# A change to a kernel

A Trainium2 kernel in Tile. Each change is traced through the code before it is run; then its result is given, and at the end why.

## The inputs

From the reference program:

~~~python
D_MODEL = 1024
BATCH = 1
SEQ = 2048
DEPTH = 1
MLA_HEADS = 8
Q_LORA_RANK = 256
KV_LORA_RANK = 256
QK_NOPE_DIM = 64
QK_ROPE_DIM = 32
V_HEAD_DIM = 64
ROPE_THETA = 10000.0
Q_BLOCK = 128
SWA_HEADS = 8
SWA_KV_HEADS = 2
SWA_HEAD_DIM = 64
WINDOW = 128
BAND_BLOCK = 128
MIX_WIDTH = MLA_HEADS * V_HEAD_DIM + SWA_HEADS * SWA_HEAD_DIM
IN_SPLITS = (Q_LORA_RANK, KV_LORA_RANK, QK_ROPE_DIM,
             SWA_HEADS * SWA_HEAD_DIM, SWA_KV_HEADS * SWA_HEAD_DIM, SWA_KV_HEADS * SWA_HEAD_DIM)
IN_WIDTH = sum(IN_SPLITS)
D_FF = 2816
CONV_WIDTH = 3
LN_EPS = 1e-5
RMS_EPS = 1e-6
DEEPNORM_ALPHA = (2.0 * DEPTH) ** 0.25
DEEPNORM_BETA = (8.0 * DEPTH) ** -0.25
NEG_BIG = -1e30
kernel_name = "hybrid_mla_swa_convffn_deepnorm"
_drawn_inputs = setup_inputs
def setup_inputs(seed: int = 0) -> dict:
    key = jax.random.key(seed)
    ks = jax.random.split(key, 20)
    f32 = jnp.float32
    def nrm(k, shape, scale):
        return jax.random.normal(k, shape, f32) * scale
    x = jax.random.normal(ks[0], (BATCH, SEQ, D_MODEL), f32)
    positions = jnp.broadcast_to(jnp.arange(SEQ, dtype=jnp.int32)[None, :], (BATCH, SEQ))
    return {
        "x": x,
        "positions": positions,
        "w_in": nrm(ks[1], (D_MODEL, IN_WIDTH), D_MODEL ** -0.5),
        "q_norm_g": 1.0 + nrm(ks[2], (Q_LORA_RANK,), 0.02),
        "w_q_b": nrm(ks[3], (Q_LORA_RANK, MLA_HEADS * (QK_NOPE_DIM + QK_ROPE_DIM)), Q_LORA_RANK ** -0.5),
        "kv_norm_g": 1.0 + nrm(ks[4], (KV_LORA_RANK,), 0.02),
        "w_kv_b": nrm(ks[5], (KV_LORA_RANK, MLA_HEADS * (QK_NOPE_DIM + V_HEAD_DIM)), KV_LORA_RANK ** -0.5),
        "swa_sinks": nrm(ks[6], (SWA_HEADS,), 0.5),
        "w_o": nrm(ks[7], (MIX_WIDTH, D_MODEL), MIX_WIDTH ** -0.5) * DEEPNORM_BETA,
        "ln1_g": 1.0 + nrm(ks[8], (D_MODEL,), 0.02),
        "ln1_b": nrm(ks[9], (D_MODEL,), 0.02),
        "w_up": nrm(ks[10], (D_MODEL, 2 * D_FF), D_MODEL ** -0.5),
        "conv_w": nrm(ks[11], (CONV_WIDTH, 1, 2 * D_FF), CONV_WIDTH ** -0.5),
        "conv_b": nrm(ks[12], (2 * D_FF,), 0.02),
        "w_down": nrm(ks[13], (D_FF, D_MODEL), D_FF ** -0.5) * DEEPNORM_BETA,
        "ln2_g": 1.0 + nrm(ks[14], (D_MODEL,), 0.02),
        "ln2_b": nrm(ks[15], (D_MODEL,), 0.02),
    }
def setup_inputs(seed=0):
    import zlib
    import numpy as np
    out = dict(_drawn_inputs(seed))
    spreads = {}
    factors = {'q_norm_g': 8.0,
     'kv_norm_g': 8.0,
     'swa_sinks': 21.689,
     'ln1_g': 2.852,
     'ln1_b': 2.734,
     'conv_b': 6.418,
     'ln2_g': 8.252,
     'ln2_b': 8.231}
    for name, (base, spread) in spreads.items():
        noise = np.random.default_rng([zlib.crc32(name.encode()), seed]).standard_normal(out[name].shape)
        drawn = base * np.exp(spread * noise) if base else spread * noise
        out[name] = __import__('jax').numpy.asarray(drawn.astype(out[name].dtype))
    for name, factor in factors.items():
        out[name] = (out[name] * factor).astype(out[name].dtype)
    return out
~~~

## The kernel

This version passes the check below. Parts that the changes do not touch are left out, as marked.

~~~python
import math
from contextlib import ExitStack
import numpy as np
import concourse.bacc as bacc
import concourse.bass as bass
import concourse.tile as tile
from concourse import mybir
from concourse.bass_utils import run_bass_kernel_spmd
from concourse.masks import make_identity
F32 = mybir.dt.float32
F32R = mybir.dt.float32r
I32 = mybir.dt.int32
AF = mybir.ActivationFunctionType
ALU = mybir.AluOpType
AX = mybir.AxisListType
PSUM = bass.MemoryType.PSUM
DRAM = bass.MemoryType.DRAM
P = 128
S = 2048
D = 1024
NT = S // P
KD = D // P
RQ = 256
RKV = 256
H = 8
NOPE = 64
ROPE = 32
HR = ROPE // 2
DQ = NOPE + ROPE
DV = 64
SH = 8
SKV = 2
SD = 64
W = 128
DFF = 2816
NF = DFF // P
W_IN = 1312
ALPHA = 2.0 ** 0.25
LN_EPS = 1e-5
RMS_EPS = 1e-6
MASKED = 2.56e32
def c12(v):
    m, e = math.frexp(v)
    return math.ldexp(round(m * 4096.0), e - 12)
class Kern:
    def __init__(self, tc, a, out):
        self.tc, self.nc, self.a, self.out = tc, tc.nc, a, out
    def rsqrt(self, pool, v, n, tag):
        nc = self.nc
        y = pool.tile([P, n], F32, name=tag + "y")
        nc.gpsimd.tensor_tensor(y, v, self.mhalf[:, 0:1].to_broadcast([P, n]) if n > 1 else self.mhalf[:, 0:1], op=ALU.pow)
        t = pool.tile([P, n], F32, name=tag + "t")
        nc.vector.tensor_mul(t, y, y)
        nc.vector.tensor_mul(t, t, v)
        nc.vector.tensor_scalar(t, t, -0.5, 1.5, op0=ALU.mult, op1=ALU.add)
        nc.vector.tensor_mul(y, y, t)
        return y
    def mm3(self, out, n, lhs, rhs):
        nc = self.nc
        for k in range(n):
            for i, (l, r) in enumerate(((0, 0), (0, 1), (1, 0))):
                nc.tensor.matmul(out, lhsT=lhs(k, l), rhs=rhs(k, r),
                                 start=(k == 0 and i == 0), stop=(k == n - 1 and i == 2))
    def consts(self, pool):
        nc = self.nc
        self.ident = pool.tile([P, P], F32, name="ident")
        make_identity(nc, self.ident)
        self.mhalf = pool.tile([P, 1], F32, name="mhalf")
        nc.gpsimd.memset(self.mhalf, -0.5)
    def positions(self, pool, tmp, ps):
        nc, a = self.nc, self.a
        pos_c = tmp.tile([NT, P], I32, name="pos_c")
        nc.sync.dma_start(out=pos_c, in_=a["positions"].rearrange("b (t p) -> (b t) p", p=P))
        part = tmp.tile([NT, 2, P], I32, name="pos_part")
        nc.vector.tensor_single_scalar(part[:, 0], pos_c, 16, op=ALU.arith_shift_right)
        nc.vector.tensor_single_scalar(part[:, 1], pos_c, 0xFFFF, op=ALU.bitwise_and)
        partf = tmp.tile([NT, 2, P], F32, name="pos_partf")
        nc.vector.tensor_copy(partf, part)
        pp = ps.tile([P, 512], F32, name="T")
        for i in range(2):
            nc.tensor.transpose(out=pp[:, i * NT:(i + 1) * NT], in_=partf[:, i], identity=self.ident[0:NT, 0:NT])
        self.pcol = pool.tile([P, 2, NT], F32, name="pcol")
# ... lines 83 to 85 left out
        invt = tmp.tile([P, HR], F32, name="invt")
        for f in range(HR):
            nc.gpsimd.memset(invt[:, f:f + 1], float(inv[f]))
        pos = tmp.tile([P, NT], F32, name="posf")
        nc.vector.scalar_tensor_tensor(pos, self.pcol[:, 0], 65536.0, self.pcol[:, 1], op0=ALU.mult, op1=ALU.add)
        sh = [P, NT, HR]
        ang = tmp.tile(sh, F32, name="ang")
# ... lines 93 to 96 left out
        for _ in range(4):
# ... lines 98 to 100 left out
        kh = tmp.tile(sh, F32, name="kh")
        nc.vector.tensor_scalar(kh, ang, 1.0 / (two_pi * 4096.0), magic, op0=ALU.mult, op1=ALU.add)
        nc.vector.tensor_scalar(kh, kh, magic, 4096.0, op0=ALU.subtract, op1=ALU.mult)
        r = tmp.tile(sh, F32, name="angr")
# ... lines 105 to 107 left out
        kl = tmp.tile(sh, F32, name="kl")
# ... lines 109 to 118 left out
        self.sin = pool.tile(sh, F32, name="sin")
        nc.scalar.activation(self.sin, r, AF.Sin)
        ra = tmp.tile(sh, F32, name="ra")
        stt(ra, r, -1.0, r, op0=ALU.mult, op1=ALU.max)
        nc.vector.tensor_scalar(ra, ra, -1.0, math.pi / 2, op0=ALU.mult, op1=ALU.add)
        self.cos = pool.tile(sh, F32, name="cos")
        nc.scalar.activation(self.cos, ra, AF.Sin)
    def phase1(self):
        nc, tc, a = self.nc, self.tc, self.a
        with ExitStack() as st:
            pool = lambda name, bufs, **k: st.enter_context(tc.tile_pool(name=name, bufs=bufs, **k))
# ... lines 130 to 135 left out
            wi = [cst.tile([P, KD, W_IN], F32R, name=f"wi{i}") for i in range(2)]
            wsrc = w_in.rearrange("(k p) c -> p k c", p=P)
            wq = [cst.tile([P, 2, H * DQ], F32R, name=f"wq{i}") for i in range(2)]
            wkv = [cst.tile([P, 2, H * 128], F32R, name=f"wkv{i}") for i in range(2)]
            gcol = cst.tile([P, 4], F32, name="gcol")
            sink = cst.tile([P, SH], F32, name="sink")
            sink8 = cst.tile([P, SH], F32, name="sink8")
            def split(hi, lo, src):
                nc.scalar.copy(hi, src)
                nc.vector.tensor_sub(lo, src, hi.bitcast(F32))
            xts = {}
            def load_x(n):
                xts[n] = io.tile([P, D], F32, name="x_nat", bufs=2)
                nc.sync.dma_start(out=xts[n], in_=x[0, n * P:(n + 1) * P, :])
            with tc.tile_pool(name="p1w", bufs=2) as wst, tc.tile_pool(name="p1pos", bufs=1) as tmp:
                load_x(0)
                for pi, (c0, n, d0) in enumerate(((0, 256, 0), (256, 256, 256), (544, 256, 512), (800, 256, 768),
                                                  (512, 32, 1024), (1056, 256, 1056))):
                    stg = wst.tile([P, KD, 256], F32, name="wstg")
# ... lines 155 to 160 left out
                g_t = wst.tile([4, P], F32, name="g_t", bufs=1)
                nc.scalar.dma_start(out=g_t[0:2], in_=a["q_norm_g"].rearrange("(k p) -> k p", p=P))
                nc.scalar.dma_start(out=g_t[2:4], in_=a["kv_norm_g"].rearrange("(k p) -> k p", p=P))
                gp = psT.tile([P, 512], F32, name="T")
                nc.tensor.transpose(out=gp[:, 0:4], in_=g_t, identity=self.ident[0:4, 0:4])
                nc.vector.tensor_copy(gcol, gp[:, 0:4])
                for nm, ws, g0, n in (("w_q_b", wq, 0, H * DQ), ("w_kv_b", wkv, 2, H * 128)):
                    stg = wst.tile([P, 2, 1024], F32, name="wstg")
# ... lines 169 to 177 left out
            kT = cst.tile([P, SKV, 6, P], F32R, name="kT")
            qTs, vSs = {}, {}
            def project(n):
# ... lines 181 to 184 left out
                for hf in range(2):
                    xTh.append([io.tile([P, 4, P], F32R, name=f"xT{i}", bufs=3) for i in range(2)])
                    t = psT.tile([P, 512], F32, name="T")
# ... lines 188 to 194 left out
                pc = psM.tile([P, 512], F32, name="M")
                self.mm3(pc, KD, xT, lambda k, i: wi[i][:, k, 0:512])
                pq = psM.tile([P, 512], F32, name="M")
                self.mm3(pq, KD, xT, lambda k, i: wi[i][:, k, 512:1024])
                pk = psM.tile([P, 512], F32, name="M")
                self.mm3(pk[:, 0:288], KD, xT, lambda k, i: wi[i][:, k, 1024:1312])
                cn = sm.tile([P, 512], F32, name="cn", bufs=1)
                ss = sm.tile([P, 2], F32, name="ss")
# ... lines 203 to 209 left out
                qs = sm.tile([P, 512], F32, name="qs", bufs=1)
                nc.scalar.copy(qs.rearrange("p (j g d) -> p g j d", j=4, g=2), pq.rearrange("p (g j d) -> p g j d", g=2, j=4))
                kk = sm.tile([P, 256], F32, name="kk", bufs=2)
                nc.scalar.copy(kk, pk[:, 32:288])
                rp = sm.tile([P, 9, 2, HR], F32, name="rp", bufs=1)
                nc.scalar.copy(rp[:, 8].rearrange("p i f -> p (i f)"), pk[:, 0:32])
                t = psT.tile([P, 512], F32, name="T")
                nc.tensor.transpose(out=t[:, 0:P], in_=kk[:, 0:P], identity=self.ident)
                khi = sm.tile([P, P], F32R, name="khi", bufs=1)
# ... lines 219 to 225 left out
                vS = sm.tile([P, SKV, 2, SD], F32R, name="vS", bufs=4)
# ... lines 227 to 230 left out
                qh = io.tile([P, SH, P], F32R, name="qh", bufs=2)
                ql = io.tile([P, 4, P], F32R, name="ql", bufs=2)
                t = psT.tile([P, 512], F32, name="T")
# ... lines 234 to 243 left out
                t = psT.tile([P, 512], F32, name="T")
                for j in range(4):
                    nc.tensor.transpose(out=t[:, j * P:(j + 1) * P], in_=cn[:, j * P:(j + 1) * P], identity=self.ident)
                cT = [sm.tile([P, 4, P], F32R, name=f"cT{i}", bufs=1) for i in range(2)]
# ... lines 248 to 250 left out
                nats = [big.tile([P, 4, 256], F32, name="nat", bufs=2) for _ in range(2)]
                for j in range(2):
                    q = psM.tile([P, 512], F32, name="M")
                    self.mm3(q[:, 0:384], 2, lambda k, i: cT[i][:, k], lambda k, i: wq[i][:, k, j * 384:(j + 1) * 384])
                    qv = q[:, 0:384].rearrange("p (h c) -> p h c", h=4)
                    nc.scalar.copy(nats[j][:, :, 0:NOPE], qv[:, :, 0:NOPE])
                    nc.vector.tensor_copy(rp[:, 4 * j:4 * j + 4].rearrange("p h i f -> p h (i f)"), qv[:, :, NOPE:DQ])
                for j in range(2):
                    kv = psM.tile([P, 512], F32, name="M")
                    self.mm3(kv, 2, lambda k, i: cT[i][:, 2 + k], lambda k, i: wkv[i][:, k, j * 512:(j + 1) * 512])
                    kvv = kv.rearrange("p (h i d) -> p h i d", h=4, i=2)
                    cp = nc.scalar.copy if j == 0 else nc.vector.tensor_copy
                    cp(nats[j][:, :, 96:160], kvv[:, :, 0])
                    cp(nats[j][:, :, 192:256], kvv[:, :, 1])
                sh = [P, 9, 2, HR]
                rc = sm.tile(sh, F32, name="rc", bufs=1)
                rs = sm.tile(sh, F32, name="rs", bufs=1)
                gt = nc.gpsimd.tensor_tensor
                r18 = lambda v: v.rearrange("p h i f -> p (h i) f")
                gt(r18(rc), r18(rp), self.cos[:, n:n + 1, :].to_broadcast([P, 18, HR]), op=ALU.mult)
                gt(r18(rs), r18(rp), self.sin[:, n:n + 1, :].to_broadcast([P, 18, HR]), op=ALU.mult)
                kr = sm.tile([P, 1, ROPE], F32, name="kr", bufs=2)
                gt(kr[:, :, 0:HR], rc[:, 8:9, 0], rs[:, 8:9, 1], op=ALU.subtract)
                gt(kr[:, :, HR:ROPE], rs[:, 8:9, 0], rc[:, 8:9, 1], op=ALU.add)
                for j in range(2):
                    hs = slice(4 * j, 4 * j + 4)
                    nat = nats[j]
                    gt(nat[:, :, NOPE:NOPE + HR], rc[:, hs, 0], rs[:, hs, 1], op=ALU.subtract)
                    gt(nat[:, :, NOPE + HR:DQ], rs[:, hs, 0], rc[:, hs, 1], op=ALU.add)
                    nc.gpsimd.tensor_copy(nat[:, :, 160:192], kr.to_broadcast([P, 4, ROPE]))
                    nc.sync.dma_start(out=self.qkv[hs, n * P:(n + 1) * P, :].rearrange("h t c -> t h c"), in_=nat)
            def window(n):
                qh, ql = qTs.pop(n)
                lo, hi = max(0, n - 1), min(NT, n + 2)
                nb = hi - lo
                nk = nb * P
                ks = slice(lo * P, hi * P)
                dist = sm.tile([P, 384], F32, name="dist", bufs=2)
                d = dist[:, 0:nk]
                pw = sm.tile([P, 2, 384], F32, name="pw", bufs=1)
                nc.sync.dma_start(out=pw[:, :, 0:nk], in_=self.prow[:, ks].unsqueeze(0).to_broadcast([P, 2, nk]))
                nc.vector.tensor_scalar(d, pw[:, 0, 0:nk], self.pcol[:, 0, n:n + 1], 65536.0, op0=ALU.subtract, op1=ALU.mult)
                nc.vector.scalar_tensor_tensor(d, pw[:, 1, 0:nk], self.pcol[:, 1, n:n + 1], d, op0=ALU.subtract, op1=ALU.add)
                nc.vector.scalar_tensor_tensor(d, d, -1.0, d, op0=ALU.mult, op1=ALU.max)
                if n > 0:
                    nc.gpsimd.affine_select(out=dist[:, 0:P], in_=dist[:, 0:P], pattern=[[1, P]], compare_op=ALU.is_ge,
                                            fill=MASKED, base=0, channel_multiplier=-1)
                if n < NT - 1:
                    nc.gpsimd.affine_select(out=dist[:, nk - P:nk], in_=dist[:, nk - P:nk], pattern=[[-1, P]],
                                            compare_op=ALU.is_ge, fill=MASKED, base=0, channel_multiplier=1)
                sl = slice(lo % 4, lo % 4 + nb)
                for g in range(SKV):
                    s = big.tile([P, 4, 384], F32, name="s", bufs=2)
                    mx = sm.tile([P, 4], F32, name="mx")
                    for j in range(4):
                        hq = g * 4 + j
                        r = slice(g * 64, g * 64 + 64)
                        sp = psS.tile([P, 512], F32, name="Sp")
                        nc.tensor.matmul(sp[:, 0:nk], lhsT=qh[:, hq], rhs=kT[:, g, sl], start=True, stop=False)
                        nc.tensor.matmul(sp[:, 0:nk], lhsT=ql[r, j], rhs=kT[r, g, sl], start=False, stop=True)
                        slope = 2.0 ** (-(g * 4 + j + 1))
                        nc.vector.scalar_tensor_tensor(s[:, j, 0:nk], d, -8.0 * slope, sp[:, 0:nk], op0=ALU.mult, op1=ALU.add)
                    nc.vector.reduce_max(mx, s[:, :, 0:nk], axis=AX.X)
                    hs = slice(g * 4, g * 4 + 4)
                    nm = sm.tile([P, 4], F32, name="nm")
                    nc.vector.tensor_max(nm, mx, sink8[:, hs])
                    nc.vector.tensor_scalar(nm, nm, -0.125, 1.0, op0=ALU.mult, op1=ALU.mult)
                    es = sm.tile([P, 4], F32, name="es")
                    nc.vector.tensor_add(es, sink[:, hs], nm)
                    nc.scalar.activation(es, es, AF.Exp)
                    sums = sm.tile([P, 4], F32, name="sums")
                    for j in range(4):
                        nc.scalar.activation(s[:, j, 0:nk], s[:, j, 0:nk], AF.Exp, bias=nm[:, j:j + 1], scale=0.125,
                                             accum_out=sums[:, j:j + 1])
                    nc.vector.tensor_add(sums, sums, es)
                    rec = sm.tile([P, 4], F32, name="rec")
                    nc.vector.reciprocal(rec, sums)
                    for j in range(4):
                        nc.gpsimd.tensor_scalar(s[:, j, 0:nk], s[:, j, 0:nk], rec[:, j:j + 1], 1.0, op0=ALU.mult, op1=ALU.mult)
                    ov = psM.tile([P, 512], F32, name="M")
                    for b in range(nb):
                        t = psT.tile([P, 512], F32, name="T")
                        for j in range(4):
                            nc.tensor.transpose(out=t[:, j * P:(j + 1) * P], in_=s[:, j, b * P:(b + 1) * P], identity=self.ident)
                        pT = [sm.tile([P, 512], F32R, name=f"pT{i}", bufs=2) for i in range(2)]
                        nc.scalar.copy(pT[0], t)
                        nc.vector.tensor_sub(pT[1], t, pT[0].bitcast(F32))
                        vb = vSs[lo + b][:, g].rearrange("p i d -> p (i d)")
                        for i in range(2):
                            nc.tensor.matmul(ov, lhsT=vb, rhs=pT[i], start=(b == 0 and i == 0), stop=(b == nb - 1 and i == 1))
                    up = sm.tile([64, 512], F32, name="ovu", bufs=1)
                    nc.scalar.copy(up, ov[64:128])
                    oT = sm.tile([64, 4, P], F32, name="oT", bufs=1)
                    nc.vector.tensor_add(oT.rearrange("p h t -> p (h t)"), ov[0:64], up)
                    r0 = H * DV + g * 256
                    nc.scalar.dma_start(out=self.mixT[r0:r0 + 256, n * P:(n + 1) * P].rearrange("(h d) t -> d h t", d=64), in_=oT)
            for n in range(NT):
                project(n)
                if n >= 1:
                    window(n - 1)
            window(NT - 1)
    def phase2(self):
        nc, tc = self.nc, self.tc
        scale = DQ ** -0.5
        CH = 512
        BPC = CH // P
        with ExitStack() as st:
            pool = lambda name, bufs, **k: st.enter_context(tc.tile_pool(name=name, bufs=bufs, **k))
            natp = pool("a_nat", 2)
            kp = pool("a_k", 2)
            vp = pool("a_v", 2)
            pp = pool("a_p", 3)
            ptp = pool("a_pt", 5)
            sm = pool("a_s", 4)
            psS = pool("aS", 2, space=PSUM)
            psT = pool("aT", 3, space=PSUM)
            psO = pool("aO", 1, space=PSUM)
            heads = {}
            def load_head(h):
                hd = heads[h] = {}
                hd["nat"] = [natp.tile([P, 4, 256], F32, name="nat2", bufs=5) for _ in range(4)]
                for c in range(4):
                    eng = nc.sync if c % 2 == 0 else nc.scalar
                    eng.dma_start(out=hd["nat"][c], in_=self.qkv[h, c * 512:(c + 1) * 512, :].rearrange("(t p) c -> p t c", p=P))
                hd["kT"] = [kp.tile([DQ, S], F32R, name=f"kT{i}") for i in range(2)]
                hd["qT"] = [[None, None] for _ in range(4)]
                hd["v"] = vp.tile([P, NT, 2, DV], F32R, name="v2")
            def prep(h, c):
                hd = heads[h]
                nat = hd["nat"][c]
                hd["qT"][c] = [kp.tile([DQ, 512], F32R, name=f"qT{i}", bufs=5) for i in range(2)]
                cs = slice(c * 512, (c + 1) * 512)
                for w in (1, 0):
                    t = psT.tile([P, 512], F32, name="T")
                    for j in range(4):
                        nc.tensor.transpose(out=t[0:DQ, j * P:(j + 1) * P], in_=nat[:, j, w * DQ:(w + 1) * DQ], identity=self.ident)
                    o = [v[:, cs] for v in hd["kT"]] if w else hd["qT"][c]
                    nc.scalar.copy(o[0], t[0:DQ])
                    nc.vector.tensor_sub(o[1], t[0:DQ], o[0].bitcast(F32))
                vs = hd["v"][:, c * 4:c * 4 + 4]
                nc.gpsimd.tensor_scalar(vs[:, :, 0], nat[:, :, 192:256], 1.0, 1.0, op0=ALU.mult, op1=ALU.mult)
                nc.gpsimd.tensor_tensor(vs[:, :, 1], nat[:, :, 192:256], vs[:, :, 0].bitcast(F32), op=ALU.subtract)
            state = {}
            def scores(h, b):
                hd = heads[h]
                c, j = divmod(b, 4)
                q = [v[:, j * P:(j + 1) * P] for v in hd["qT"][c]]
                p = pp.tile([P, S], F32, name="p")
                mx = sm.tile([P, 2], F32, name="mx")
                sps = []
                for hf in range(2):
                    sp = psS.tile([P, 1024], F32, name="Sp")
                    for cc in range(2):
                        k0 = hf * 1024 + cc * 512
                        for i, (l, r) in enumerate(((0, 0), (0, 1), (1, 0))):
                            nc.tensor.matmul(sp[:, cc * 512:(cc + 1) * 512], lhsT=q[l], rhs=hd["kT"][r][:, k0:k0 + 512],
                                             start=(i == 0), stop=(i == 2))
                    nc.vector.reduce_max(mx[:, hf:hf + 1], sp, axis=AX.X)
                    sps.append(sp)
                nm = sm.tile([P, 1], F32, name="nm")
                nc.vector.tensor_scalar(nm, mx[:, 0:1], mx[:, 1:2], -scale, op0=ALU.max, op1=ALU.mult)
                sums = sm.tile([P, 2], F32, name="sums")
                for hf in range(2):
                    nc.scalar.activation(p[:, hf * 1024:(hf + 1) * 1024], sps[hf], AF.Exp, bias=nm, scale=scale,
                                         accum_out=sums[:, hf:hf + 1])
                rec = sm.tile([P, 1], F32, name="rec")
                nc.vector.tensor_add(rec, sums[:, 0:1], sums[:, 1:2])
                nc.vector.reciprocal(rec, rec)
                for hf in range(2):
                    ps = p[:, hf * 1024:(hf + 1) * 1024]
                    nc.gpsimd.tensor_scalar(ps, ps, rec, 1.0, op0=ALU.mult, op1=ALU.mult)
                state[h, b] = p
            pts = {}
            def transposes(h, b):
                c, j = divmod(b, BPC)
                p = state.pop((h, b))
                for g in range(4):
                    if j == 0:
                        pts[h, c, g] = [ptp.tile([P, 4, CH], F32R, name=f"pt{i}") for i in range(2)]
                    t = psT.tile([P, 512], F32, name="T")
                    for i in range(4):
                        kt = g * 4 + i
                        nc.tensor.transpose(out=t[:, i * P:(i + 1) * P], in_=p[:, kt * P:(kt + 1) * P], identity=self.ident)
                    tv = t.rearrange("p (k q) -> p k q", k=4)
                    o = [v[:, :, j * P:(j + 1) * P] for v in pts[h, c, g]]
                    nc.scalar.copy(o[0], tv)
                    nc.vector.tensor_sub(o[1], tv, o[0].bitcast(F32))
            outs = {}
            def values(h, c, g):
                if g == 0:
                    outs[h, c] = psO.tile([P, 512], F32, name="O")
                ov = outs[h, c]
                pt = pts.pop((h, c, g))
                for i in range(4):
                    vb = heads[h]["v"][:, g * 4 + i].rearrange("p i d -> p (i d)")
                    for w in range(2):
                        nc.tensor.matmul(ov[:, 0:CH], lhsT=vb, rhs=pt[w][:, i], start=(g == 0 and i == 0 and w == 0),
                                         stop=(g == 3 and i == 3 and w == 1))
                if g == 3:
                    up = sm.tile([64, CH], F32, name="ovu", bufs=2)
                    nc.scalar.copy(up, ov[64:128, 0:CH])
                    oT = sm.tile([64, CH], F32, name="oT", bufs=2)
                    nc.vector.tensor_add(oT, ov[0:64, 0:CH], up)
                    nc.sync.dma_start(out=self.mixT[h * DV:(h + 1) * DV, c * CH:(c + 1) * CH], in_=oT)
            load_head(0)
            for c in range(4):
                prep(0, c)
            steps = [(h, b) for h in range(H) for b in range(NT)]
            todo = []
            for i, (h, b) in enumerate(steps):
                if b == 0 and h + 1 < H:
                    load_head(h + 1)
                scores(h, b)
                if i > 0:
                    transposes(*steps[i - 1])
                    ph, pb = steps[i - 1]
                    if pb % BPC == BPC - 1:
                        todo += [(ph, pb // BPC, g) for g in range(4)]
                n = {0: 2, 1: 1, 2: 1, 3: 0}[b % 4]
                if b % 4 == 0:
                    n = 2
                for _ in range(n):
                    if todo:
                        values(*todo.pop(0))
                if b % 4 == 3 and h + 1 < H:
                    prep(h + 1, b // 4)
            transposes(*steps[-1])
            todo += [(H - 1, 3, g) for g in range(4)]
            for t in todo:
                values(*t)
    def norm(self, pool, r, out, g, b, tag):
        nc = self.nc
        st = pool.tile([P, 2, nc.vector.BN_STATS_DIM], F32, name=tag + "st")
        rv = r.rearrange("p (c f) -> p c f", c=2)
        for c in range(2):
            nc.vector.bn_stats(out=st[:, c], in_=rv[:, c])
        mv = pool.tile([P, nc.vector.BN_AGGR_DIM], F32, name=tag + "mv")
        nc.vector.bn_aggr(out=mv, in_=st)
        ve = pool.tile([P, 1], F32, name=tag + "ve")
        nc.vector.tensor_scalar(ve, mv[:, 1:2], LN_EPS, 1.0, op0=ALU.add, op1=ALU.mult)
        rstd = self.rsqrt(pool, ve, 1, tag)
        nc.vector.tensor_scalar(r, r, mv[:, 0:1], rstd, op0=ALU.subtract, op1=ALU.mult)
        nc.gpsimd.tensor_mul(r, r, g)
        nc.gpsimd.tensor_add(out, r, b)
    def phase3(self):
        nc, tc, a = self.nc, self.tc, self.a
        with ExitStack() as st:
            pool = lambda name, bufs, **k: st.enter_context(tc.tile_pool(name=name, bufs=bufs, **k))
# ... lines 499 to 503 left out
            wo = [cst.tile([P, KD, D], F32R, name=f"wo{i}") for i in range(2)]
            for k in range(KD):
                stg = io.tile([P, D], F32, name="wstg", bufs=2)
                nc.sync.dma_start(out=stg, in_=a["w_o"][k * P:(k + 1) * P, :])
                nc.gpsimd.tensor_scalar(wo[0][:, k], stg, 1.0, 1.0, op0=ALU.mult, op1=ALU.mult)
                nc.gpsimd.tensor_tensor(wo[1][:, k], stg, wo[0][:, k].bitcast(F32), op=ALU.subtract)
            g1 = cst.tile([P, D], F32, name="g1")
            b1 = cst.tile([P, D], F32, name="b1")
            nc.scalar.dma_start(out=g1, in_=a["ln1_g"].unsqueeze(0).to_broadcast([P, D]))
            nc.scalar.dma_start(out=b1, in_=a["ln1_b"].unsqueeze(0).to_broadcast([P, D]))
            mv = self.mixT.rearrange("(k p) t -> p k t", p=P)
            CT = 256
            for c in range(S // CT):
                m = mp.tile([P, KD, CT], F32, name="m")
                nc.sync.dma_start(out=m, in_=mv[:, :, c * CT:(c + 1) * CT])
                mh = [mp.tile([P, KD, CT], F32R, name=f"mh{i}") for i in range(2)]
                nc.scalar.copy(mh[0], m)
                nc.vector.tensor_sub(mh[1], m, mh[0].bitcast(F32))
                for t in range(CT // P):
                    n = c * (CT // P) + t
                    xr = io.tile([P, D], F32, name="xr")
                    nc.scalar.dma_start(out=xr, in_=a["x"][0, n * P:(n + 1) * P, :])
                    r = io.tile([P, D], F32, name="r")
                    for hf in range(2):
                        o = psM.tile([P, 512], F32, name="M")
                        self.mm3(o, KD, lambda k, i: mh[i][:, k, t * P:(t + 1) * P], lambda k, i: wo[i][:, k, hf * 512:(hf + 1) * 512])
                        cs = slice(hf * 512, (hf + 1) * 512)
                        nc.vector.scalar_tensor_tensor(r[:, cs], xr[:, cs], ALPHA, o, op0=ALU.mult, op1=ALU.add)
                    y = io.tile([P, D], F32, name="y")
                    self.norm(sm, r, y, g1, b1, "n1")
                    nc.sync.dma_start(out=self.y[n * P:(n + 1) * P, :], in_=y)
    def phase4(self):
        nc, tc, a = self.nc, self.tc, self.a
        TH = S // 2
        NTH = TH // P
        NC = TH + 2
        CW = NC // 3
        with ExitStack() as st:
            pool = lambda name, bufs, **k: st.enter_context(tc.tile_pool(name=name, bufs=bufs, **k))
# ... lines 543 to 550 left out
            g2 = cst.tile([P, D], F32, name="g2")
            b2 = cst.tile([P, D], F32, name="b2")
            nc.scalar.dma_start(out=g2, in_=a["ln2_g"].unsqueeze(0).to_broadcast([P, D]))
            nc.scalar.dma_start(out=b2, in_=a["ln2_b"].unsqueeze(0).to_broadcast([P, D]))
            cw = cst.tile([P, 4, 2 * NF], F32, name="cw")
            for i in range(4):
                stg = wp.tile([2 * NF, P], F32, name="cwstg", bufs=1)
                src = a["conv_w"][i, 0] if i < 3 else a["conv_b"]
                nc.scalar.dma_start(out=stg, in_=src.rearrange("(t p) -> t p", p=P))
                t = psD.tile([P, 512], F32, name="Dn")
                nc.tensor.transpose(out=t[:, 0:2 * NF], in_=stg, identity=self.ident[0:2 * NF, 0:2 * NF])
                nc.vector.tensor_copy(cw[:, i], t[:, 0:2 * NF])
            def half(hf):
                t0 = hf * TH
                yT = [yp.tile([P, KD, NC], F32R, name=f"yT{i}") for i in range(2)]
                accs = []
                for n in range(NTH):
                    acc = yp.tile([P, D], F32, name=f"acc{n}")
                    accs.append(acc)
                    nc.sync.dma_start(out=acc, in_=self.y[t0 + n * P:t0 + (n + 1) * P, :])
                    for q in range(2):
                        t = psU.tile([P, 512], F32, name="U")
                        for j in range(4):
                            k = q * 4 + j
                            nc.tensor.transpose(out=t[:, j * P:(j + 1) * P], in_=acc[:, k * P:(k + 1) * P], identity=self.ident)
                        tv = t.rearrange("p (k t) -> p k t", k=4)
                        o = [v[:, q * 4:q * 4 + 4, 1 + n * P:1 + (n + 1) * P] for v in yT]
                        nc.scalar.copy(o[0], tv)
                        nc.vector.tensor_sub(o[1], tv, o[0].bitcast(F32))
                for col, tok in ((0, t0 - 1), (NC - 1, t0 + TH)):
# ... lines 581 to 584 left out
                    row = sm.tile([KD, P], F32, name="halo")
                    nc.scalar.dma_start(out=row, in_=self.y[tok].rearrange("(k p) -> k p", p=P))
                    t = psU.tile([P, 512], F32, name="U")
# ... lines 588 to 591 left out
                def wsplit(src, name, bufs):
                    stg = wp.tile([P, D], F32, name="wstg", bufs=3)
                    nc.sync.dma_start(out=stg if src.shape[0] == P and len(src.shape) == 2 else stg.rearrange("p (k c) -> p k c", k=KD), in_=src)
                    w = [wp.tile([P, D], F32R, name=f"{name}{i}", bufs=bufs) for i in range(2)]
                    nc.gpsimd.tensor_scalar(w[0], stg, 1.0, 1.0, op0=ALU.mult, op1=ALU.mult)
                    nc.gpsimd.tensor_tensor(w[1], stg, w[0].bitcast(F32), op=ALU.subtract)
                    return w
                wup = a["w_up"].rearrange("(k p) c -> p k c", p=P)
                def up(f, c):
                    w = wsplit(wup[:, :, f * P:(f + 1) * P], "wu", 3)
                    hr = hp.tile([P, NC], F32, name="hr")
                    for i in range(3):
                        u = psU.tile([P, 512], F32, name="U")
                        cs = slice(i * CW, (i + 1) * CW)
                        self.mm3(u[:, 0:CW], KD, lambda k, p: w[p][:, k * P:(k + 1) * P], lambda k, p: yT[p][:, k, cs])
                        nc.scalar.copy(hr[:, cs], u[:, 0:CW])
                        yield
                    nc.scalar.activation(c, hr[:, 1:1 + TH], AF.Identity, scale=cw[:, 1, f:f + 1], bias=cw[:, 3, f:f + 1])
                    nc.vector.scalar_tensor_tensor(c, hr[:, 0:TH], cw[:, 0, f:f + 1], c, op0=ALU.mult, op1=ALU.add)
                    nc.vector.scalar_tensor_tensor(c, hr[:, 2:2 + TH], cw[:, 2, f:f + 1], c, op0=ALU.mult, op1=ALU.add)
                def gate(f, res):
                    g = hp.tile([P, TH], F32, name="cg", bufs=1)
                    u = hp.tile([P, TH], F32, name="cu", bufs=1)
                    yield from up(f, g)
                    nc.scalar.activation(g, g, AF.Gelu)
                    yield from up(NF + f, u)
                    nc.vector.tensor_mul(u, u, g)
                    at = [ap.tile([P, TH], F32R, name=f"at{i}", bufs=3) for i in range(2)]
                    nc.scalar.copy(at[0], u)
                    nc.vector.tensor_sub(at[1], u, at[0].bitcast(F32))
                    res.append((at, wsplit(a["w_down"][f * P:(f + 1) * P, :], "wd", 3)))
                def down(group, first):
                    for n in range(NTH):
                        for q in range(2):
                            d = psD.tile([P, 512], F32, name="Dn")
                            cs = slice(q * 512, (q + 1) * 512)
                            self.mm3(d, len(group), lambda k, i: group[k][0][i][:, n * P:(n + 1) * P],
                                     lambda k, i: group[k][1][i][:, cs])
                            if first:
                                nc.vector.scalar_tensor_tensor(accs[n][:, cs], accs[n][:, cs], ALPHA, d, op0=ALU.mult, op1=ALU.add)
                            else:
                                nc.vector.tensor_add(accs[n][:, cs], accs[n][:, cs], d)
                            yield
# ... lines 635 to 651 left out
    def run(self, phases=(1, 2, 3, 4)):
        tc = self.tc
        with ExitStack() as st:
            cst = st.enter_context(tc.tile_pool(name="cst", bufs=1))
            dr = st.enter_context(tc.tile_pool(name="scratch", bufs=1, space=DRAM))
            self.qkv = dr.tile([H, S, 256], F32, name="qkv")
            self.mixT = dr.tile([D, S], F32, name="mixT")
            self.y = dr.tile([S, D], F32, name="y")
            self.prow = dr.tile([2, S], F32, name="prow")
            self.consts(cst)
            for i in phases:
                getattr(self, f"phase{i}")()
INS = ["x", "positions", "w_in", "q_norm_g", "w_q_b", "kv_norm_g", "w_kv_b", "swa_sinks", "w_o", "ln1_g", "ln1_b",
       "w_up", "conv_w", "conv_b", "w_down", "ln2_g", "ln2_b"]
def build(arrays, phases=(1, 2, 3, 4)):
    nc = bacc.Bacc("TRN2", target_bir_lowering=False, num_devices=1)
    aps = {}
    for name in INS:
        v = arrays[name]
        aps[name] = nc.dram_tensor(f"in_{name}", v.shape, mybir.dt.from_np(v.dtype), kind="ExternalInput").ap()
    out = nc.dram_tensor("out", (1, S, D), F32, kind="ExternalOutput").ap()
    with tile.TileContext(nc) as tc:
        Kern(tc, aps, out).run(phases)
    return nc
def kernel(**inputs):
    arrays = {name: np.ascontiguousarray(inputs[name]) for name in INS}
    nc = build(arrays)
    r = run_bass_kernel_spmd(nc, [{f"in_{k}": v for k, v in arrays.items()}], core_ids=[0])
    return r.results[0]["out"]
~~~

## The check

Each version is built for the chip and then run in the instruction-level simulator with its race detector on. The run must end, and the outputs must be finite and agree with the reference within bounds. A version can fail by a data race, a semaphore race, a deadlock, NaN or inf, wrong values, a read of memory that it has not written, or a refusal by the build. The simulator fills memory that was never written with NaN and refuses most reads of bytes that still belong to an earlier tile. Tile gives a tile its slot at its first write; tiles of one tag take their slots in the order in which the code first writes them, while other ready work may be reordered; a deadlock over slots is found when the kernel is built. The race detector takes semaphore waits and drains, with what follows from them, as order. Queue order serves between TensorE's matmuls and transposes, except in the row-tile case below; on another engine it does not order a compute instruction's write after an earlier compute instruction's read, whatever the distance. It also counts as data races, when nothing orders them, two engines on one PSUM bank and 32-partition quadrant, reads included; two matmuls from different row tiles of one tiling mode into one bank and quadrant; and two Pool instructions in which different Q7 cores both read or both write the same 16 partitions, the cores being counted from each operand's start partition. A wait on an engine's compute instruction covers its earlier compute instructions. Most reads of SBUF or PSUM bytes last written under another tensor's name are refused, padding included.

## Change 1, to the kernel above

~~~diff
--- before.py
+++ after.py
@@ -352,132 +352,168 @@
     def phase2(self):
         nc, tc = self.nc, self.tc
         scale = DQ ** -0.5
-        CH = 512
-        BPC = CH // P
         with ExitStack() as st:
             pool = lambda name, bufs, **k: st.enter_context(tc.tile_pool(name=name, bufs=bufs, **k))
             natp = pool("a_nat", 2)
             kp = pool("a_k", 2)
             vp = pool("a_v", 2)
-            pp = pool("a_p", 3)
-            ptp = pool("a_pt", 5)
+            pp = pool("a_p", 5)
+            ptp = pool("a_pt", 6)
             sm = pool("a_s", 4)
             psS = pool("aS", 2, space=PSUM)
             psT = pool("aT", 3, space=PSUM)
             psO = pool("aO", 1, space=PSUM)
-            heads = {}
-            def load_head(h):
-                hd = heads[h] = {}
-                hd["nat"] = [natp.tile([P, 4, 256], F32, name="nat2", bufs=5) for _ in range(4)]
-                for c in range(4):
-                    eng = nc.sync if c % 2 == 0 else nc.scalar
-                    eng.dma_start(out=hd["nat"][c], in_=self.qkv[h, c * 512:(c + 1) * 512, :].rearrange("(t p) c -> p t c", p=P))
-                hd["kT"] = [kp.tile([DQ, S], F32R, name=f"kT{i}") for i in range(2)]
-                hd["qT"] = [[None, None] for _ in range(4)]
-                hd["v"] = vp.tile([P, NT, 2, DV], F32R, name="v2")
-            def prep(h, c):
-                hd = heads[h]
-                nat = hd["nat"][c]
-                hd["qT"][c] = [kp.tile([DQ, 512], F32R, name=f"qT{i}", bufs=5) for i in range(2)]
-                cs = slice(c * 512, (c + 1) * 512)
-                for w in (1, 0):
-                    t = psT.tile([P, 512], F32, name="T")
-                    for j in range(4):
-                        nc.tensor.transpose(out=t[0:DQ, j * P:(j + 1) * P], in_=nat[:, j, w * DQ:(w + 1) * DQ], identity=self.ident)
-                    o = [v[:, cs] for v in hd["kT"]] if w else hd["qT"][c]
-                    nc.scalar.copy(o[0], t[0:DQ])
-                    nc.vector.tensor_sub(o[1], t[0:DQ], o[0].bitcast(F32))
-                vs = hd["v"][:, c * 4:c * 4 + 4]
-                nc.gpsimd.tensor_scalar(vs[:, :, 0], nat[:, :, 192:256], 1.0, 1.0, op0=ALU.mult, op1=ALU.mult)
-                nc.gpsimd.tensor_tensor(vs[:, :, 1], nat[:, :, 192:256], vs[:, :, 0].bitcast(F32), op=ALU.subtract)
-            state = {}
-            def scores(h, b):
-                hd = heads[h]
+            kTs, vs, qTs, natk, natq = {}, {}, {}, {}, {}
+            rows = lambda h, c, c0, c1: self.qkv[h, c * 512:(c + 1) * 512, c0:c1].rearrange("(t p) c -> p t c", p=P)
+            def load_kv(h, c):
+                natk[h, c] = natp.tile([P, 4, 160], F32, name="natk")
+                nc.sync.dma_start(out=natk[h, c], in_=rows(h, c, 96, 256))
+            def load_q(h, c):
+                natq[h, c] = natp.tile([P, 4, DQ], F32, name="natq")
+                nc.sync.dma_start(out=natq[h, c], in_=rows(h, c, 0, DQ))
+            late = []
+            def drain():
+                while late:
+                    late.pop(0)()
+            def transposed(src, dst):
+                t = psT.tile([P, 512], F32, name="T")
+                for j in range(4):
+                    nc.tensor.transpose(out=t[0:DQ, j * P:(j + 1) * P], in_=src[:, j, 0:DQ], identity=self.ident)
+                nc.scalar.copy(dst[0], t[0:DQ])
+                late.append(lambda: nc.vector.tensor_sub(dst[1], t[0:DQ], dst[0].bitcast(F32)))
+            def prep_k(h, c):
+                if c == 0:
+                    kTs[h] = [kp.tile([DQ, S], F32R, name=f"kT{i}") for i in range(2)]
+                transposed(natk[h, c], [v[:, c * 512:(c + 1) * 512] for v in kTs[h]])
+            def prep_v(h, c):
+                if c == 0:
+                    vs[h] = vp.tile([P, NT, 2, DV], F32R, name="v2")
+                nat = natk.pop((h, c))
+                v = vs[h][:, c * 4:c * 4 + 4]
+                nc.gpsimd.tensor_scalar(v[:, :, 0], nat[:, :, 96:160], 1.0, 1.0, op0=ALU.mult, op1=ALU.mult)
+                nc.gpsimd.tensor_tensor(v[:, :, 1], nat[:, :, 96:160], v[:, :, 0].bitcast(F32), op=ALU.subtract)
+            def prep_q(h, c):
+                qTs[h, c] = [kp.tile([DQ, 512], F32R, name=f"qT{i}", bufs=3) for i in range(2)]
+                transposed(natq.pop((h, c)), qTs[h, c])
+            pts, outs = {}, {}
+            def pt_tr(h, b, p, g):
+                t = psT.tile([P, 512], F32, name="T")
+                for i in range(4):
+                    k0 = (g % 2) * 512 + i * P
+                    nc.tensor.transpose(out=t[:, i * P:(i + 1) * P], in_=p[g // 2][:, k0:k0 + P], identity=self.ident)
+                return t.rearrange("p (k q) -> p k q", k=4)
+            def pt_out(h, b, g):
                 c, j = divmod(b, 4)
-                q = [v[:, j * P:(j + 1) * P] for v in hd["qT"][c]]
-                p = pp.tile([P, S], F32, name="p")
-                mx = sm.tile([P, 2], F32, name="mx")
-                sps = []
-                for hf in range(2):
-                    sp = psS.tile([P, 1024], F32, name="Sp")
-                    for cc in range(2):
-                        k0 = hf * 1024 + cc * 512
-                        for i, (l, r) in enumerate(((0, 0), (0, 1), (1, 0))):
-                            nc.tensor.matmul(sp[:, cc * 512:(cc + 1) * 512], lhsT=q[l], rhs=hd["kT"][r][:, k0:k0 + 512],
-                                             start=(i == 0), stop=(i == 2))
-                    nc.vector.reduce_max(mx[:, hf:hf + 1], sp, axis=AX.X)
-                    sps.append(sp)
-                nm = sm.tile([P, 1], F32, name="nm")
-                nc.vector.tensor_scalar(nm, mx[:, 0:1], mx[:, 1:2], -scale, op0=ALU.max, op1=ALU.mult)
-                sums = sm.tile([P, 2], F32, name="sums")
-                for hf in range(2):
-                    nc.scalar.activation(p[:, hf * 1024:(hf + 1) * 1024], sps[hf], AF.Exp, bias=nm, scale=scale,
-                                         accum_out=sums[:, hf:hf + 1])
-                rec = sm.tile([P, 1], F32, name="rec")
-                nc.vector.tensor_add(rec, sums[:, 0:1], sums[:, 1:2])
-                nc.vector.reciprocal(rec, rec)
-                for hf in range(2):
-                    ps = p[:, hf * 1024:(hf + 1) * 1024]
-                    nc.gpsimd.tensor_scalar(ps, ps, rec, 1.0, op0=ALU.mult, op1=ALU.mult)
-                state[h, b] = p
-            pts = {}
-            def transposes(h, b):
-                c, j = divmod(b, BPC)
-                p = state.pop((h, b))
-                for g in range(4):
-                    if j == 0:
-                        pts[h, c, g] = [ptp.tile([P, 4, CH], F32R, name=f"pt{i}") for i in range(2)]
-                    t = psT.tile([P, 512], F32, name="T")
-                    for i in range(4):
-                        kt = g * 4 + i
-                        nc.tensor.transpose(out=t[:, i * P:(i + 1) * P], in_=p[:, kt * P:(kt + 1) * P], identity=self.ident)
-                    tv = t.rearrange("p (k q) -> p k q", k=4)
-                    o = [v[:, :, j * P:(j + 1) * P] for v in pts[h, c, g]]
-                    nc.scalar.copy(o[0], tv)
-                    nc.vector.tensor_sub(o[1], tv, o[0].bitcast(F32))
-            outs = {}
+                if j == 0:
+                    pts[h, c, g] = [ptp.tile([P, 4, 512], F32R, name=f"pt{i}") for i in range(2)]
+                return [v[:, :, j * P:(j + 1) * P] for v in pts[h, c, g]]
             def values(h, c, g):
                 if g == 0:
                     outs[h, c] = psO.tile([P, 512], F32, name="O")
                 ov = outs[h, c]
                 pt = pts.pop((h, c, g))
                 for i in range(4):
-                    vb = heads[h]["v"][:, g * 4 + i].rearrange("p i d -> p (i d)")
+                    vb = vs[h][:, g * 4 + i].rearrange("p i d -> p (i d)")
                     for w in range(2):
-                        nc.tensor.matmul(ov[:, 0:CH], lhsT=vb, rhs=pt[w][:, i], start=(g == 0 and i == 0 and w == 0),
+                        nc.tensor.matmul(ov, lhsT=vb, rhs=pt[w][:, i], start=(g == 0 and i == 0 and w == 0),
                                          stop=(g == 3 and i == 3 and w == 1))
-                if g == 3:
-                    up = sm.tile([64, CH], F32, name="ovu", bufs=2)
-                    nc.scalar.copy(up, ov[64:128, 0:CH])
-                    oT = sm.tile([64, CH], F32, name="oT", bufs=2)
-                    nc.vector.tensor_add(oT, ov[0:64, 0:CH], up)
-                    nc.sync.dma_start(out=self.mixT[h * DV:(h + 1) * DV, c * CH:(c + 1) * CH], in_=oT)
-            load_head(0)
+            def values_out(h, c):
+                ov = outs.pop((h, c))
+                up = sm.tile([64, 512], F32, name="ovu", bufs=2)
+                nc.scalar.copy(up, ov[64:128])
+                oT = sm.tile([64, 512], F32, name="oT", bufs=2)
+                nc.vector.tensor_add(oT, ov[0:64], up)
+                nc.sync.dma_start(out=self.mixT[h * DV:(h + 1) * DV, c * 512:(c + 1) * 512], in_=oT)
+            def period(cur, prev, av, extra):
+                if cur:
+                    h, b = cur
+                    q = [v[:, (b % 4) * P:(b % 4 + 1) * P] for v in qTs[h, b // 4]]
+                    mx = sm.tile([P, 2], F32, name="mx")
+                    sps = []
+                    for hf in range(2):
+                        sp = psS.tile([P, 1024], F32, name="Sp")
+                        sps.append(sp)
+                        for cc in range(2):
+                            k0 = hf * 1024 + cc * 512
+                            for i, (l, r) in enumerate(((0, 0), (0, 1), (1, 0))):
+                                nc.tensor.matmul(sp[:, cc * 512:(cc + 1) * 512], lhsT=q[l], rhs=kTs[h][r][:, k0:k0 + 512],
+                                                 start=(i == 0), stop=(i == 2))
+                        nc.vector.reduce_max(mx[:, hf:hf + 1], sp, axis=AX.X)
+                        if hf == 0:
+                            drain()
+                    nm = sm.tile([P, 1], F32, name="nm")
+                    nc.vector.tensor_scalar(nm, mx[:, 0:1], mx[:, 1:2], -scale, op0=ALU.max, op1=ALU.mult)
+                    sums = sm.tile([P, 2], F32, name="sums")
+                    p = [pp.tile([P, 1024], F32, name="p") for _ in range(2)]
+                def exp(hf):
+                    if cur:
+                        nc.scalar.activation(p[hf], sps[hf], AF.Exp, bias=nm, scale=scale, accum_out=sums[:, hf:hf + 1])
+                if prev:
+                    (ph, pb), pv = prev
+                    o = [pt_out(ph, pb, g) for g in range(3)]
+                    ts = []
+                    for g in range(3):
+                        ts.append(pt_tr(ph, pb, pv, g))
+                        if g < 2:
+                            nc.scalar.copy(o[g][0], ts[g])
+                exp(0)
+                if prev:
+                    for g in range(2):
+                        nc.vector.tensor_sub(o[g][1], ts[g], o[g][0].bitcast(F32))
+                    nc.scalar.copy(o[2][0], ts[2])
+                    nc.vector.tensor_sub(o[2][1], ts[2], o[2][0].bitcast(F32))
+                exp(1)
+                if av:
+                    values(*av)
+                if cur:
+                    rec = sm.tile([P, 1], F32, name="rec")
+                    nc.vector.tensor_add(rec, sums[:, 0:1], sums[:, 1:2])
+                    nc.vector.reciprocal(rec, rec)
+                    for hf in range(2):
+                        nc.gpsimd.tensor_scalar(p[hf], p[hf], rec, 1.0, op0=ALU.mult, op1=ALU.mult)
+                if prev:
+                    o3 = pt_out(ph, pb, 3)
+                    t3 = pt_tr(ph, pb, pv, 3)
+                    nc.scalar.copy(o3[0], t3)
+                    late.append(lambda: nc.vector.tensor_sub(o3[1], t3, o3[0].bitcast(F32)))
+                if av and av[2] == 3:
+                    values_out(av[0], av[1])
+                for f, *x in extra:
+                    f(*x)
+                return (cur, p) if cur else None
+            load_q(0, 0)
             for c in range(4):
-                prep(0, c)
-            steps = [(h, b) for h in range(H) for b in range(NT)]
-            todo = []
-            for i, (h, b) in enumerate(steps):
-                if b == 0 and h + 1 < H:
-                    load_head(h + 1)
-                scores(h, b)
-                if i > 0:
-                    transposes(*steps[i - 1])
-                    ph, pb = steps[i - 1]
-                    if pb % BPC == BPC - 1:
-                        todo += [(ph, pb // BPC, g) for g in range(4)]
-                n = {0: 2, 1: 1, 2: 1, 3: 0}[b % 4]
-                if b % 4 == 0:
-                    n = 2
-                for _ in range(n):
-                    if todo:
-                        values(*todo.pop(0))
-                if b % 4 == 3 and h + 1 < H:
-                    prep(h + 1, b // 4)
-            transposes(*steps[-1])
-            todo += [(H - 1, 3, g) for g in range(4)]
-            for t in todo:
-                values(*t)
+                load_kv(0, c)
+                prep_k(0, c)
+                prep_v(0, c)
+            prep_q(0, 0)
+            drain()
+            blocks = [(h, b) for h in range(H) for b in range(NT)]
+            with tc.manual_schedule(engines=None):
+                prev, todo = None, []
+                for h, b in blocks:
+                    c, j = divmod(b, 4)
+                    nh, ncn = (h, c + 1) if c < 3 else (h + 1, 0)
+                    extra = []
+                    if j == 0:
+                        if nh < H:
+                            extra.append((load_q, nh, ncn))
+                        if h + 1 < H:
+                            extra.append((load_kv, h + 1, c))
+                    if j == 1 and h + 1 < H:
+                        extra.append((prep_k, h + 1, c))
+                    if j == 3 and h + 1 < H:
+                        extra.append((prep_v, h + 1, c))
+                    if j == 2 and nh < H:
+                        extra.append((prep_q, nh, ncn))
+                    if prev and prev[0][1] % 4 == 3:
+                        todo += [(prev[0][0], prev[0][1] // 4, g) for g in range(4)]
+                    prev = period((h, b), prev, todo.pop(0) if todo else None, extra)
+                todo += [(H - 1, 3, g) for g in range(4)]
+                period(None, prev, todo.pop(0), [])
+                drain()
+                while todo:
+                    period(None, None, todo.pop(0), [])
     def norm(self, pool, r, out, g, b, tag):
         nc = self.nc
         st = pool.tile([P, 2, nc.vector.BN_STATS_DIM], F32, name=tag + "st")
~~~

### Trace

1. The hunks, in order.
 - Removed: `CH`, `BPC`, `load_head`, `prep`, `scores`, `transposes` and the step loop.
 - Pools: `a_p` 3 to 5 with half-size tiles, `a_pt` 5 to 6. `nat2` splits into `natk` and `natq` (2 each), `qT` 5 to 3.
 - Loads: `load_kv` takes columns 96:256, `load_q` takes 0:96, all on sync.
 - `late`/`drain`: some low-part subtractions are issued later.
 - `prep_k`, `prep_v`, `prep_q`: `kT`, `v2`, `qT` and PSUM tag `T`.
 - `pt_tr`, `pt_out`, `values`, `values_out`: tags `T`, `pt0/1`, `O`, `ovu`, `oT`.
 - `period`: scores, exp, previous block's transposes, one value group, extras.
 - The loop runs under `tc.manual_schedule(engines=None)`, with a tail.

2. Space, bytes per partition. `natk` 2·2560 = 5120, `natq` 2·1536 = 3072, `kT` 2·2·8192 = 32768, `qT` 2·3·2048 = 12288, `v2` 2·8192 = 16384, `p` 5·4096 = 20480, `pt` 2·6·8192 = 98304, `ovu` and `oT` 8192. The sum is 196608, plus about 512 for padded statistics. The old large tiles came to 204800, so the total shrinks. PSUM is 2·2 + 3 + 1 = 8 banks, as before.

3. Do the new column offsets match? Phase 1 writes q at 0:96, k at 96:192 and v at 192:256. `natk` starts at 96, so k is local 0:96 (`src[:, j, 0:DQ]`) and v is local 96:160, which `prep_v` reads. Both destination shapes equal their sources. The bytes come from `self.qkv`, written in phase 1 under the same tensor name. This closes.

4. Do the deferred lambdas bind the right tiles? In `transposed`, `t` and `dst` belong to that call; in `period`, `o3` and `t3` belong to that call and are not rebound. `drain` empties the list first in, first out. Each lambda writes its own tile or slice of a tile.

5. Can a reader be traced before a deferred write? Dependency tracking follows trace order, so this would give wrong or unwritten data.
 - `kT` at start: `drain()` comes before the loop. For h+1, `prep_k` runs at j = 1 and is drained at j = 2. For c = 3 that is b = 14, before head h+1 starts.
 - `qT`: `prep_q` at j = 2, drained at j = 3 after `reduce_max` of half 0, read at the next j = 0.
 - `pt` group 3: block b's low part is appended in period b+1 and drained in b+2. For chunk 0, the last column block 3 is appended in period 4 and drained in 5. Groups 0 to 3 are popped in periods 4, 5, 6, 7, so group 3 comes after.
 - Groups 0 to 2 have both parts written before `values(*av)` in the same period.
 All readers follow their writers.

6. `pt` slots. Period 5 opens chunk 1. Chunk 0 still holds groups 1, 2, 3, and new groups 0, 1, 2 make exactly 6. `values` of group 1 then frees one, and only then is new group 3 first written. A middle trip (period 9) repeats it. In the last chunk nothing new opens. Six suffice.

7. `p` slots. Each period first writes two at the exps while only the second of the previous block's two is still read, so 3 of 5 are held. The older pair was last read by `pt_tr` of group 3 one period earlier. This closes without needing the fifth.

8. `kT` and `v2` turnover. `kT` of head h+1 is first written at b = 1 of h, and head h-1's scores are over. `v2` of h+1 is first written at b = 3, when `values(h-1, 3, 3)` has just been traced ahead of the extras. Two slots each suffice. `natk` loads at j = 0 and is last read at j = 3; `natq` loads at j = 0 and is last read at j = 2. `qT` holds at most two chunks of three.

9. `O` has one slot. For chunk 0, group 0 writes it in period 4 and `values_out` reads it in period 7. Chunk 1 first writes in period 8. The ACT and DVE readers depend on nothing in period 8. No cycle.

10. `T` slots, steady state. Groups 0, 1, 2 fill three; `t3` needs group 0's, whose subtraction is traced earlier. An extra `T` needs group 1's. The next period drains both deferred ones before its group 0. Trace order alone is enough here.

11. `T` at start. Four `prep_k` calls and `prep_q` open five `T` tiles with every subtraction deferred. The fourth needs a release whose DVE instruction is traced later. This lies outside `manual_schedule`; that subtraction needs only tile 1 and its ACT copy, so it is ready work and frees the slot.

12. `T` in the tail. Period (7,15) leaves its `t3` deferred, and `period(None, prev, ...)` skips `drain()`, which sits under `if cur`. Groups 0 and 1 take the other two slots. Group 2's transpose finds three held: old `t3`, `ts[0]`, `ts[1]`. Is that a deadlock? By engine order, ACT copies groups 0 and 1; DVE's next instruction is the subtraction of group 0, which needs only `ts[0]` and its copy. It frees a slot, group 2 proceeds, and the old `t3` goes at the later `drain()`. No engine's own order forms a cycle if a freed slot may go to any tile. It would lock under one global instruction order or fixed slot rotation. The printed lines do not settle what `engines=None` imposes; an `engines` argument suggests order per engine.

13. Tail values. `todo` is empty after (7,15); it gets four groups. Group 0 runs in the first tail period, then `drain()` writes group 3's low parts, and groups 1 to 3 follow, with `values_out` at group 3. `exp` returns without touching `sps`. Python names are all bound.

14. Engines and banks. Pool touches only SBUF; ACT and DVE read PSUM as before, narrow dtypes are absent, and each `Sp` matmul stays in one bank. Each bank's accumulation group has start on its first matmul; `O` is alone in its bank, so interleaved transposes in `T` cannot clear its bits, as the Trainium skill's page "PSUM — Partial Sum Buffer" describes the zero region.
 Maximum, sum and reciprocal keep the old arithmetic. Tile's dependencies order the halves of `p` across ACT, Pool and TensorE.

15. Weighing. No certain fault was found. The riskiest place is step 12, group 2's transpose in the tail, closed by `nc.vector.tensor_sub(o[g][1], ts[g], o[g][0].bitcast(F32))` for g = 0, which can run and free a bank. The forecast is a pass, with a slot deadlock at build as the main alternative.

Verdict before the run: it passes the check (chance of passing: 73 in 100).

### Result

The version passed the check.

## Why change 1 passed

A near version deadlocked:

~~~text
DeadlockException: Deadlock detected!
Tile v2_7397 (needed by I-7405, InstTensorScalarPtr from kernel.py::387) is waiting for a slot of tag 'v2' (without tag= or offset=, a tile's tag is its name) of pool 'a_v' (bufs=2); all of that tag's slots are held by v2_6077, v2_6231.
If the tiles on a line above must be live at the same time, raise bufs= for their tag or give some of them another tag.
  line 701, in kernel: nc = build(arrays)
  line 696, in build: with tile.TileContext(nc) as tc:
~~~

From that version to this one (the hunks that bear on the fault; 5 others are left out):

~~~diff
--- before.py
+++ after.py
@@ -377,11 +381,13 @@
                     nc.tensor.transpose(out=t[0:DQ, j * P:(j + 1) * P], in_=src[:, j, 0:DQ], identity=self.ident)
                 nc.scalar.copy(dst[0], t[0:DQ])
-                nc.vector.tensor_sub(dst[1], t[0:DQ], dst[0].bitcast(F32))
-            def prep_kv(h, c):
+                late.append(lambda: nc.vector.tensor_sub(dst[1], t[0:DQ], dst[0].bitcast(F32)))
+            def prep_k(h, c):
                 if c == 0:
                     kTs[h] = [kp.tile([DQ, S], F32R, name=f"kT{i}") for i in range(2)]
+                transposed(natk[h, c], [v[:, c * 512:(c + 1) * 512] for v in kTs[h]])
+            def prep_v(h, c):
+                if c == 0:
                     vs[h] = vp.tile([P, NT, 2, DV], F32R, name="v2")
                 nat = natk.pop((h, c))
-                transposed(nat, [v[:, c * 512:(c + 1) * 512] for v in kTs[h]])
                 v = vs[h][:, c * 4:c * 4 + 4]
                 nc.gpsimd.tensor_scalar(v[:, :, 0], nat[:, :, 96:160], 1.0, 1.0, op0=ALU.mult, op1=ALU.mult)
@@ -492,5 +502,7 @@
                             extra.append((load_kv, h + 1, c))
                     if j == 1 and h + 1 < H:
-                        extra.append((prep_kv, h + 1, c))
+                        extra.append((prep_k, h + 1, c))
+                    if j == 3 and h + 1 < H:
+                        extra.append((prep_v, h + 1, c))
                     if j == 2 and nh < H:
                         extra.append((prep_q, nh, ncn))
~~~

The fragile place is `v2`, with two slots. When the last block of head h-1 becomes `prev`, `todo` gains four groups, so `values(h-1, 3, g)` for g = 0, 1, 2, 3 runs in periods b = 0, 1, 2, 3 of head h. Head h-1's `v2` is therefore read until b = 3, and head h holds the other slot.

The near version wrote head h+1's `v2` in `prep_kv` at `if j == 1`, with groups 2 and 3 still to come. Its message has the `tensor_scalar` that first writes a `v2` tile waiting, with both slots held; the heads are likely 0, 1 and 2. Under order per engine the cycle closes: this Pool write blocks the later Pool scaling of block 2's `p`; TensorE's transposes of that `p` stand before `values(h-1, 3, 3)`, the release.

This version allocates in `prep_v`, called at `if j == 3`. Extras run after `values(*av)`, so at b = 3 the last reader is already traced, and nothing before it needs the new tile. `kT` may stay at j = 1, since head h-1's scores are finished. The rule, a slot at first write and a deadlock found at build, is in the stated check; the release points come from the code.

On a chip. No chip run of this version is shown, and a pass in the simulator leaves that open.

The trace in hindsight. The forecast was right. Step 8 decided it, with "`values(h-1, 3, 3)` has just been traced ahead of the extras". It named the line order that protects `v2`, though it spent one sentence on it and step 15 ranked the tail's `T` slots as riskier. Step 2's 196608 and 204800 bytes recount correctly, as do the six `pt` slots of step 6. Step 12 rested on a guess about what `engines=None` imposes; the pass settles that neither the tail nor step 11's start locks at build.

To carry over. When preparation of the next head moves within a manually scheduled pipeline, count for each tag separately in which period the oldest tile's last reader is issued, delayed value groups included, and check that the new tile's first write comes after it.
